# A change to a kernel

A Trainium2 kernel in raw Bass. Each change is traced through the code before it is run; then its result is given, and at the end why.

## The inputs

From the reference program:

~~~python
D_MODEL = 1024
BATCH = 1
SEQ = 256
DEPTH = 2
GRID_W = 64
CTX_LEN = 256
RMS_EPS = 1e-6
N_MOD = 9
FFN_HIDDEN = 2816
GM_GROUPS = 4
GM_WIDTH = 512
GM_CHUNK = 128
DN_HEADS = 4
DN_HEAD_DIM = 128
DN_WIDTH = DN_HEADS * DN_HEAD_DIM
DN_CONV = 5
DN_CHUNK = 64
MLA_HEADS = 8
MLA_NOPE = 64
MLA_ROPE = 32
MLA_QK = MLA_NOPE + MLA_ROPE
MLA_V = 64
MLA_WIDTH = MLA_HEADS * MLA_V
MLA_Q_LORA = 384
MLA_KV_LORA = 256
Q_BLOCK = 128
ROPE_BASE = 10000.0
N_BRANCH = 3
IN_SPLITS = (2 * GM_WIDTH, 3 * DN_WIDTH, DN_WIDTH, 4 * DN_HEADS, MLA_Q_LORA, MLA_KV_LORA + MLA_ROPE, N_BRANCH * D_MODEL)
IN_WIDTH = sum(IN_SPLITS)
kernel_name = 'hybrid_gmlp_deltanet_mla_prefix_dit'
_drawn_inputs = setup_inputs
def setup_inputs(seed: int = 0) -> dict:
    key = jax.random.key(seed)
    keys = iter(jax.random.split(key, 48))
    f32 = jnp.float32
    L, D = DEPTH, D_MODEL
    def nrm(shape, scale):
        return jax.random.normal(next(keys), shape, f32) * scale
    def gain(shape):
        return 1.0 + 0.05 * jax.random.normal(next(keys), shape, f32)
    dt = jnp.exp(jax.random.uniform(next(keys), (L, 2, DN_HEADS), f32, math.log(1e-3), math.log(1e-1)))
    a_log = jnp.log(jax.random.uniform(next(keys), (L, 2, DN_HEADS), f32, 1.0, 16.0))
    return {
        'x': nrm((BATCH, SEQ, D), 1.0),
        'c': nrm((BATCH, D), 1.0),
        'ctx': nrm((BATCH, CTX_LEN, D), 1.0),
        'c_ctx': nrm((D,), 1.0),
        'ada_w': nrm((L, D, N_MOD * D), D ** -0.5),
        'ada_b': nrm((L, N_MOD * D), 0.02),
        'ffn1_norm': gain((L, D)),
        'ffn1_w_gu': nrm((L, D, 2 * FFN_HIDDEN), D ** -0.5),
        'ffn1_w_down': nrm((L, FFN_HIDDEN, D), FFN_HIDDEN ** -0.5),
        'mix_norm': gain((L, D)),
        'w_in': nrm((L, D, IN_WIDTH), D ** -0.5),
        'gm_ln': gain((L, GM_WIDTH)),
        'gm_ws': nrm((L, GM_GROUPS, GM_CHUNK, GM_CHUNK), GM_CHUNK ** -0.5),
        'gm_bs': 1.0 + nrm((L, GM_GROUPS, GM_CHUNK), 0.1),
        'dn_conv': nrm((L, DN_CONV, 3 * DN_WIDTH), DN_CONV ** -0.5),
        'dn_a_log': a_log,
        'dn_dt_bias': jnp.log(jnp.expm1(dt)),
        'dn_out_norm': gain((L, DN_HEAD_DIM)),
        'mla_q_norm': gain((L, MLA_Q_LORA)),
        'mla_w_uq': nrm((L, MLA_Q_LORA, MLA_HEADS * MLA_QK), MLA_Q_LORA ** -0.5),
        'mla_kv_norm': gain((L, MLA_KV_LORA)),
        'mla_w_ukv': nrm((L, MLA_KV_LORA, MLA_HEADS * (MLA_NOPE + MLA_V)), MLA_KV_LORA ** -0.5),
        'mla_qk_norm_q': gain((L, MLA_QK)),
        'mla_qk_norm_k': gain((L, MLA_QK)),
        'w_branch_gm': nrm((L, GM_WIDTH, D), GM_WIDTH ** -0.5),
        'w_branch_dn': nrm((L, DN_WIDTH, D), DN_WIDTH ** -0.5),
        'w_branch_mla': nrm((L, MLA_WIDTH, D), MLA_WIDTH ** -0.5),
        'w_out': nrm((L, D, D), D ** -0.5),
        'ffn2_norm': gain((L, D)),
        'ffn2_w_gu': nrm((L, D, 2 * FFN_HIDDEN), D ** -0.5),
        'ffn2_w_down': nrm((L, FFN_HIDDEN, D), FFN_HIDDEN ** -0.5),
    }
def setup_inputs(seed=0):
    import zlib
    import numpy as np
    out = dict(_drawn_inputs(seed))
    spreads = {}
    factors = {'gm_ln': 3.185,
     'dn_out_norm': 3.54,
     'mla_q_norm': 8.0,
     'mla_kv_norm': 7.604,
     'mla_qk_norm_q': 8.0,
     'mla_qk_norm_k': 8.0}
    for name, (base, spread) in spreads.items():
        noise = np.random.default_rng([zlib.crc32(name.encode()), seed]).standard_normal(out[name].shape)
        drawn = base * np.exp(spread * noise) if base else spread * noise
        out[name] = jnp.asarray(drawn.astype(out[name].dtype))
    for name, factor in factors.items():
        out[name] = (out[name] * factor).astype(out[name].dtype)
    return out
~~~

## The kernel

This version passes the check below. Parts that the changes do not touch are left out, as marked.

~~~python
from contextlib import ExitStack
import numpy as np
import concourse.bass as bass
from concourse import mybir
F32 = mybir.dt.float32
F32R = mybir.dt.float32r
ACT = mybir.ActivationFunctionType
ALU = mybir.AluOpType
AX = mybir.AxisListType
P = 128
D = 1024
DC = D // P
SEQ = 256
CTX = 256
T = SEQ + CTX
DEPTH = 2
FFN = 2816
FC = FFN // P
# ... lines 19 to 21 left out
HEADS = 4
MH = 8
NOPE = 64
ROPE = 32
QK = NOPE + ROPE
# ... lines 27 to 31 left out
UNIT = 256
PANEL = 8 * UNIT
RING = 3
# ... lines 35 to 59 left out
    def put(name, a, rows=slice(0, P)):
# ... lines 61 to 80 left out
    half = ROPE // 2
# ... lines 82 to 94 left out
    def half(a):
        if pending:
            out.append(np.concatenate([pending.pop(), a.reshape(P, -1)], axis=1))
        else:
            pending.append(a.reshape(P, -1))
# ... lines 100 to 103 left out
        for part in parts:
# ... lines 105 to 113 left out
    def std(w, c0):
        chunk(w, c0)
        chunk(w, c0 + P)
# ... lines 117 to 120 left out
    def ffn(l, f, carry):
        gu, down = inp[f"ffn{f + 1}_w_gu"][l], inp[f"ffn{f + 1}_w_down"][l]
        a = ADA_FIRST
        for i in range(FC // 2):
            for main in (2 * i * P, FFN + 2 * i * P):
                std(gu, main)
                if carry is not None:
                    ada(carry, a)
                    a += 1
        for g in range(4):
            for s in range(3):
                std(down[s * D:(s + 1) * D], 2 * g * P)
                if carry is not None and (3 * g + s) % 2 == 0:
                    ada(carry, a)
                    a += 1
        assert carry is None or a == ADA_PANELS
# ... lines 137 to 149 left out
        last = np.zeros((D, UNIT), np.float32)
# ... lines 151 to 186 left out
        def put(name, a, rows=slice(0, P)):
# ... lines 188 to 206 left out
    both = [np.concatenate([inp["ada_b"][l], inp["ffn1_norm"][l], inp["mix_norm"][l], inp["ffn2_norm"][l]])
            for l in range(DEPTH)]
# ... lines 209 to 216 left out
    def ffn(l, f, carry):
        a = ADA_FIRST
        start[l, "gu", f] = len(out)
        for i in range(FC):
            out.append("split")
            if carry is not None:
                ada(carry, a)
                a += 1
        start[l, "down", f] = len(out)
        for q in range(12):
            out.append("split")
            if carry is not None and q % 2 == 0:
                ada(carry, a)
                a += 1
# ... lines 231 to 249 left out
KINDS, START, ADA_AT = panel_kinds()
# ... lines 251 to 254 left out
    def add(key, who):
        number[key] = len(owner)
        owner.append(who)
# ... lines 258 to 302 left out
def backbone(nc, wts, par_d, cst_d, mod_d, x_d, c_d, out_d):
    number, owner, counts = product_owners()
    split_before = np.cumsum([0] + [k == "split" for k in KINDS]).tolist()
    with ExitStack() as ctx:
        def sb(name, shape, dt=F32):
            return ctx.enter_context(nc.sbuf_tensor(name, shape, dt))
        def sem(name):
            return ctx.enter_context(nc.semaphore(name))
# ... lines 311 to 314 left out
        u_hi = sb("u_hi", [P, DC, T], F32R)
        u_lo = sb("u_lo", [P, DC, T], F32R)
        sq = sb("sq", [P, 4, T])
        rt = sb("rt", [P, 2, T])
        par = sb("par", [P, NPAR])
        cst = sb("cst", [P, NCST])
        cond = sb("cond", [P, DC, 2])
        cond32 = sb("cond32", [P, DC, 32])
        ada_turned = sb("ada_turned", [P, 256])
        mod_par = sb("mod_par", [P, DEPTH, 96])
# ... lines 325 to 330 stand in the diff
        def at(name, slot, n, dt=F32):
            return nc.alloc_sbuf_tensor_at(name, [P, n, T], dt, offset=base + slot * SLOT)
        h_hi = at("hidden_hi", 0, FC, F32R)
        h_lo = at("hidden_lo", FC, FC, F32R)
# ... lines 335 to 338 left out
        m_hi = at("m_hi", 0, DC, F32R)
        m_lo = at("m_lo", DC, DC, F32R)
# ... lines 341 to 368 left out
        S = view(16, 2)
# ... lines 370 to 407 left out
        eps = small[:, 228:229]
        out_eps, query_eps = small[:, 229:230], small[:, 230:231]
        key_norm, inverse = [small[:, a:a + 16].rearrange("p (t c) -> p t c", c=HEADS) for a in (240, 192)]
        out_root = small[:, 192:208].rearrange("p (c t) -> p c t", c=HEADS)
        bank = [ctx.enter_context(nc.psum_tensor(f"bank{i}", [P, 512], F32)) for i in range(8)]
        def C(name, rows=slice(0, P)):
# ... lines 414 to 418 left out
        ident, ones = C("ident"), C("ones")
# ... lines 420 to 434 left out
        u_rounded = sem("u_rounded")
# ... lines 436 to 441 left out
        y_rest_ready = sem("y_rest_ready")
        m_rounded = sem("m_rounded")
        cond_ready = sem("cond_ready")
        cond_zeroed = sem("cond_zeroed")
# ... lines 446 to 455 stand in the diff
        gmv_stats_ready = sem("gmv_stats_ready")
        gmv_root_ready = sem("gmv_root_ready")
        ya_ready = sem("ya_ready")
        borders_zeroed = sem("borders_zeroed")
# ... lines 460 to 518 left out
        m_rest_ready = sem("m_rest_ready")
# ... lines 520 to 526 left out
        class Steps:
            def __init__(self, eng, s):
                self.eng, self.s, self.n = eng, s, 0
            def __call__(self, ins):
                ins.then_inc(self.s, 1)
                self.n += 1
# ... lines 533 to 556 stand in the diff
        ROOTED = [0, 4 + 2 * 4]
        TURNED = [0, 2 * 4 + 2 * 4]
        def halves(nt):
            return [(0, slice(0, SEQ)), (1, slice(SEQ, T))][:nt // SEQ]
        def count_after(q, who):
            return counts[who][q + 1]
        def wait_drained(eng, key):
            q = number[key] if isinstance(key, tuple) else key
            eng.wait_ge(drained[owner[q]], count_after(q, owner[q]))
        def wait_product(eng, key):
            eng.wait_ge(product_made, number[key] + 1)
        def bank_of(key):
            return bank[number[key] % 4]
# ... lines 570 to 573 left out
        BEFORE, BEHIND = [LOW, HIGH], [HIGH, LOW]
# ... lines 575 to 581 left out
        class Splits:
# ... lines 583 to 593 left out
            def upto(self, n):
                while self.n < len(SPLITS) and SPLITS[self.n] < n:
                    self.next()
        @block.sync
        def _(sp):
# ... lines 599 to 615 left out
        def _(pool):
# ... lines 617 to 621 left out
            for l in range(DEPTH):
# ... lines 623 to 627 left out
                for j in range(4):
# ... lines 629 to 640 left out
                    for d in range(2):
                        rows = BEFORE[d]
# ... lines 643 to 648 left out
                        pool.tensor_tensor(beside[rows, :, :], beside[rows, :, :], factor,
                                           ALU.mult).then_inc(beside_ready[d], 1)
        @block.scalar
        def _(act):
            step = Steps(act, act_step)
            def round_panel(n, sb):
                for part in range(2):
                    b = 2 * sb + part
                    if part == 0:
                        act.wait_ge(panel_in[n % RING], 16 * (n // RING + 1))
                    if b >= HALVES:
# ... lines 660 to 697 stand in the diff
                h0 = FC * (2 * l + f)
                def pair(i):
                    def rounded(c):
                        act.wait_ge(drained["v"], v0 + 2 * i + c + 1)
                        act.activation(h_hi[:, 2 * i + c, 0:w], sg[:, c, 0:w], ACT.Copy).then_inc(hidden_rounded, 1)
                    def gate(c):
                        act.wait_ge(product_made, q0 + 1 + 4 * i + c)
                        if i:
                            act.wait_ge(hidden_ready, h0 + 2 * i + c - 1)
                        act.activation(sg[:, c, 0:w], bank[(q0 + c) % 4][:, 0:w], ACT.Silu).then_inc(drained["a"], 1)
                    splits.next()
                    gate(0)
                    gate(1)
                    splits.next()
                    rounded(0)
                    rounded(1)
                splits.upto(START[l, "gu", f] + 1)
                for i in range(FC // 2):
                    pair(i)
                splits.past((l, "down", f), 22)
            act.wait_ge(cond_in, 16)
            step(act.activation(cond[:, :, :], cond[:, :, :], ACT.Silu))
            step.wait()
# ... lines 721 to 726 left out
            for l in range(DEPTH):
                w = width(l)
                nt = w // P
# ... lines 730 to 738 stand in the diff
                    wait_product(act, (l, "gmu", c))
                    act.activation(ya[:, c, 0:w], bank_of((l, "gmu", c))[:, 0:w],
                                   ACT.Gelu_apprx_tanh).then_inc(drained["a"], 1)
                for p in range(2):
                    splits.upto(START[l, "gmv"] + p + 2)
                    for t in range(nt):
                        wait_product(act, (l, "gmv", p, t))
                        act.activation(gv[:, t, p * UNIT:(p + 1) * UNIT], bank_of((l, "gmv", p, t))[:, 0:UNIT],
                                       ACT.Gelu_apprx_tanh).then_inc(drained["a"], 1)
                act.wait_ge(gmv_stats_ready, l + 1)
                act.activation(lnr[:, 0:nt], mv[:, 0:nt, 1], ACT.Sqrt, bias=eps[:, :]).then_inc(gmv_root_ready, 1)
# ... lines 750 to 754 left out
                def latent_root(n, dst, tiles, size):
                    act.wait_ge(latent_summed, 2 * l + n + 1)
                    act.activation(dst[:, 0:tiles], bank[7][:, 4 * n:4 * n + tiles], ACT.Sqrt, bias=eps[:, :],
                                   scale=1.0 / size).then_inc(latent_rooted, 1)
# ... lines 759 to 773 left out
                def token_tile(key, n, scale, cols, dst):
# ... lines 775 to 777 left out
                    act.activation(sq[:, n % 4, 0:cols], bank_of(key)[:, 0:cols], ACT.Square,
                                   scale=scale).then_inc(tok_squared, 1)
# ... lines 780 to 948 left out
                for j in range(4):
# ... lines 950 to 966 left out
                    for d in range(2):
                        rows, cols = BEFORE[d], BEHIND[d]
# ... lines 969 to 987 left out
                act.activation(out_root[:, :, 0:nt], bank[4][:, 0:16].rearrange("p (c t) -> p c t", c=HEADS)[:, :, 0:nt], ACT.Sqrt,
                               bias=out_eps, scale=1.0 / P).then_inc(outs_rooted, 1)
# ... lines 990 to 992 left out
                for pair in range(DC // 2):
                    h0 = pair * 9
                    for b in range(3):
                        for c in range(2):
# ... lines 997 to 1001 left out
                            act.activation(sig[:, 2 * b + c, 0:w], bank_of(key)[:, 0:w],
                                           ACT.Sigmoid).then_inc(drained["a"], 1)
# ... lines 1004 to 1006 left out
                    for b in range(3):
                        splits.past((l, "merge"), h0 + 6 + b)
                    for c in range(2):
                        act.wait_ge(m_added, DC * l + 2 * pair + c + 1)
# ... lines 1011 to 1017 stand in the diff
            class Weights:
                def __init__(self):
                    self.n, self.part = 0, 0
                    self.release, self.left, self.following = None, None, None
# ... lines 1022 to 1042 left out
                def half(self, width=P):
                    if self.part == 0:
                        self.skip()
                    n, part = self.n, self.part
                    assert KINDS[n] == "split"
                    sb = split_before[n]
                    self.part = 1 - part
                    if part == 0:
                        pe.wait_ge(first_rest_ready, sb + 1)
                        self.left = self.release
                        self.release = None
                    else:
                        pe.wait_ge(panel_left[n % RING], n // RING + 1)
                        self.n += 1
                        self.left = None
                    self.following = None
                    b = 2 * sb + part
                    self.owed, self.unreported, self.count = self.unreported, 1, 0
                    return [x[:, b % HALVES, :].rearrange("p (k n) -> p k n", n=width) for x in (w_hi, w_lo)]
# ... lines 1062 to 1079 left out
            weights = Weights()
            def free_bank(key):
                q = number[key]
                if q >= 4:
                    wait_drained(pe, q - 4)
# ... lines 1085 to 1089 left out
            def split_matmul(out, lhs, rhs, start, stop):
                for n, (a, b) in enumerate(((0, 0), (1, 0), (0, 1))):
                    last = weights.used(pe.matmul(out, lhs[a], rhs[b], start=start and n == 0, stop=stop and n == 2))
                return last
# ... lines 1094 to 1109 left out
            def ada_sums(l, n):
# ... lines 1111 to 1113 left out
                conditions = ada_conditions(l, n)
                for s in range(conditions):
                    total = ada_home(l, n)[s].rearrange("p a (j n) -> p (a j) n", n=256)
                    for j in range(4):
# ... lines 1118 to 1131 stand in the diff
                    free_bank(key)
                    for k in range(DC):
                        if ready is not None:
                            pe.wait_ge(ready, base + k + 1)
                        last = split_matmul(bank_of(key)[:, 0:w], [x[:, k, :] for x in w2],
# ... lines 1137 to 1162 stand in the diff
                    pair(i)
                    if carry is not None and i % 2:
                        ada_sums(carry, 2 + i // 2)
                hid = (h_hi, h_lo)
                for g in range(4):
                    for s in range(3):
                        for c in range(2):
                            w2 = weights.half()
                            key = (l, "down", f, 2 * g + c)
                            if g == 0 and c == 0:
# ... lines 1173 to 1178 stand in the diff
                            if s == 2:
                                last.then_inc(product_made, 1)
                            if carry is not None and (g, s, c) in ((1, 0, 1), (3, 2, 0)):
                                ada_sums(carry, 7 if g == 1 else 8)
            pe.wait_ge(cond_ready, 1)
# ... lines 1184 to 1202 stand in the diff
                        w2 = weights.half(UNIT)
                        for t in range(nt):
                            key = (l, "gmv", p, t)
                            if part == 0:
# ... lines 1207 to 1211 left out
                            if part == 1:
                                last.then_inc(product_made, 1)
# ... lines 1214 to 1471 left out
                for i in range(HEADS):
                    pe.wait_ge(outs_squared, HEADS * l + i + 1)
                    for t in range(nt):
                        total = bank[4][:, 4 * i + t:4 * i + t + 1]
# ... lines 1476 to 1478 left out
                def spread_root(i):
# ... lines 1480 to 1482 left out
                    for t in range(nt):
                        last = pe.matmul(bank[5 + i % 2][:, t * P:(t + 1) * P], out_root[:, i, t:t + 1].to_broadcast([P, P]),
                                         ident, start=True, stop=True)
                    last.then_inc(outs_spread, 1)
                for gq in range(4):
# ... lines 1488 to 1495 left out
                    for b in range(3):
                        w2 = weights.half(UNIT)
                        if gq == 0:
                            pe.wait_ge(y_rest_ready, 3 * (l + 1))
                        for c in range(2):
                            key = (l, "branch", 2 * gq + c, b)
                            free_bank(key)
                            for k in range(4):
                                last = split_matmul(bank_of(key)[:, 0:w], [x[:, k, c * P:(c + 1) * P] for x in w2],
                                                    [x[b][:, k, 0:w] for x in (y_hi, y_lo)], k == 0, k == 3)
# ... lines 1506 to 1516 stand in the diff
            tt, ts, stt = dve.tensor_tensor, dve.tensor_scalar, dve.scalar_tensor_tensor
            ada_panels = iter([n for n, kind in enumerate(KINDS) if kind == "ada"] + [N_PANELS])
            ada_of = {at: key for key, at in ADA_AT.items()}
            next_ada = next(ada_panels)
            def ada_products(at):
# ... lines 1522 to 1526 left out
                dve.wait_ge(panel_in[at % RING], 16 * (at // RING + 1))
                panel = ring[:, at % RING * PANEL:(at % RING + 1) * PANEL].rearrange("p (k a t) -> p k a t", k=2, a=2)
                conditions = ada_conditions(l, n)
                made = [None, None]
# ... lines 1531 to 1533 left out
                for kk in range(2):
                    k = 2 * i + kk
                    for s in range(conditions):
                        total = ada_home(l, n)[s]
# ... lines 1538 to 1550 left out
                else:
                    last.then_inc(panel_left[at % RING], 1)
            def rest_of_panel(n, sb):
# ... lines 1554 to 1557 left out
                for part in range(2):
                    b = 2 * sb + part
                    dve.wait_ge(weights_rounded, b + 1)
                    tt(w_lo[:, b % HALVES, :], half_source(n % RING, part),
# ... lines 1562 to 1579 stand in the diff
                    last = tt(total, total, fresh, ALU.add)
                    if k < DC - 2:
# ... lines 1582 to 1616 stand in the diff
                    at = ADA_AT[l, UNIT_PANELS * n + UNIT_PANELS - 1]
                    dve.wait_ge(panel_left[at % RING], at // RING + 1)
                else:
                    dve.wait_ge(ada_summed, unit - 1)
                dve.transpose(ada_turned[:, :], bank[7 - unit % 2][:, 0:256]).then_inc(ada_read, 1)
                dve.wait_ge(ada_read, unit + 1)
                m = mods[:, l, n * DC:(n + 1) * DC, :]
                step(tt(m, ada_turned[:, :].rearrange("p (c s) -> p c s", s=32)[:, :, 0:2],
                        mod_par[:, l, n * DC:(n + 1) * DC].unsqueeze(2).to_broadcast([P, DC, 2]), ALU.add))
                step.wait()
                i, what = divmod(n, 3)
                if what == 1:
                    step(stt(scales[:, l, i, :, :], m, 1.0,
                             mod_par[:, l, 72 + i * DC:72 + (i + 1) * DC].unsqueeze(2).to_broadcast([P, DC, 2]),
                             ALU.add, ALU.mult))
                    step.wait()
                elif n in (2, 8):
# ... lines 1634 to 1648 stand in the diff
                h0 = FC * (2 * l + f)
                def pair(i):
                    def up(c):
                        dve.wait_ge(product_made, q0 + 4 * i + 3 + c)
                        dve.wait_ge(drained["a"], a0 + 2 * i + c + 1)
                        tt(sg[:, c, 0:w], sg[:, c, 0:w], bank[(q0 + 2 + c) % 4][:, 0:w],
                           ALU.mult).then_inc(drained["v"], 1)
                    def rest(c):
                        dve.wait_ge(hidden_rounded, h0 + 2 * i + c + 1)
                        tt(h_lo[:, 2 * i + c, 0:w], sg[:, c, 0:w], h_hi[:, 2 * i + c, 0:w].bitcast(F32),
                           ALU.subtract).then_inc(hidden_ready, 1)
# ... lines 1660 to 1663 left out
                    rest(1)
                splits.upto(START[l, "gu", f] + 1)
                for i in range(FC // 2):
# ... lines 1667 to 1679 stand in the diff
            def rope(dst, src, tmp, cos, sin):
                n = src.shape[1]
                def table(x):
# ... lines 1683 to 1687 left out
                if dst is src:
                    step.wait()
                step(tt(dst, src, table(cos), ALU.mult))
                step.wait()
                return tt(dst, dst, tmp, ALU.add)
# ... lines 1693 to 1708 stand in the diff
                for t in range(nt):
                    wait_drained(dve, (l, "gmv", 1, t))
                    step(dve.bn_stats(stats, gv[:, t, :]))
                    step.wait()
                    step(dve.bn_aggr(mv[:, t, :], stats))
                    step.wait()
# ... lines 1715 to 1717 left out
                step.wait()
# ... lines 1719 to 2007 left out
                for pair in range(DC // 2):
                    h0 = pair * 9
                    splits.past((l, "merge"), h0 + 5)
                    for b in range(3):
                        splits.past((l, "merge"), h0 + 6 + b)
                        for c in range(2):
# ... lines 2014 to 2019 left out
                            if b:
                                wait_drained(dve, key)
                                last = tt(m, m, mtmp[:, c, 0:w], ALU.add)
                                if b == 1:
                                    step(last)
                                    step.wait()
                                else:
                                    last.then_inc(m_added, 1)
                    for c in range(2):
                        j = 2 * pair + c
                        dve.wait_ge(m_rounded, DC * l + j + 1)
                        tt(m_lo[:, j, 0:w], macc[:, c, 0:w], m_hi[:, j, 0:w].bitcast(F32),
                           ALU.subtract).then_inc(m_rest_ready, 1)
                    if pair % 2 and l + 1 < DEPTH:
                        modulations(l + 1, pair // 2)
# ... lines 2035 to 2045 stand in the diff
    from concourse.bass_utils import run_bass_kernel_spmd
    inp = {k: np.asarray(v) for k, v in inputs.items()}
    arrays = {
# ... lines 2049 to 2061 left out
~~~

## The check

Each version is built for the chip and then run in the instruction-level simulator with its race detector on. The run must end, and the outputs must be finite and agree with the reference within bounds. A version can fail by a data race, a semaphore race, a deadlock, NaN or inf, wrong values, a read of memory that it has not written, or a refusal by the build. The simulator fills memory that was never written with NaN and refuses most reads of bytes that still belong to an earlier tile.

## Change 1, to the kernel above

~~~diff
--- before.py
+++ after.py
@@ -325,6 +325,7 @@
         mods = sb("mods", [P, DEPTH, 72, 2])
         scales = sb("scales", [P, DEPTH, 3, DC, 2])
         small = sb("small", [P, 256])
+        norm_roots = sb("norm_roots", [P, 8])
         SLOT = T * 4
         base = -(-nc.sbuf_base // 32) * 32
         sb("arena", [P, 48 * T])
@@ -446,10 +447,14 @@
         mods_ready = sem("mods_ready")
         product_made = sem("product_made")
         drained = {"a": sem("drained_by_act"), "v": sem("drained_by_dve")}
-        squares = sem("squares")
-        summed = sem("summed")
-        roots = sem("roots")
-        root_used = sem("root_used")
+        partial_ready = sem("partial_ready")
+        first_made = sem("first_made")
+        first_residual = sem("first_residual")
+        last_squared = sem("last_squared")
+        tokens_summed = sem("tokens_summed")
+        tokens_rooted = sem("tokens_rooted")
+        tokens_inverted = sem("tokens_inverted")
+        tokens_spread = sem("tokens_spread")
         chunk_scaled = sem("chunk_scaled")
         u_rest_ready = sem("u_rest_ready")
         gmv_normed = sem("gmv_normed")
@@ -533,24 +538,35 @@
                 return self.n
             def wait(self, n=None):
                 self.eng.wait_ge(self.s, self.n if n is None else n)
-        def unit_plan():
-            plan, n, m = {}, 0, 0
-            def add(key, k):
-                nonlocal n, m
-                plan[key] = (n, m, k)
-                n += 1
-                m += k
+        def norm_parts():
+            parts, first = {}, {}
+            n = 0
             for l in range(DEPTH):
-                add((l, "norm", 0), 2)
-                add((l, "norm", 1), 2)
-                add((l, "norm", 2), 2)
-            return plan
-        units = unit_plan()
+                for i in range(3):
+                    both = [(0, slice(0, SEQ)), (1, slice(SEQ, T))]
+                    if l + 1 == DEPTH and i == 2:
+                        parts[l, i] = [both[:1]]
+                    elif l == i == 0:
+                        parts[l, i] = [both]
+                    else:
+                        parts[l, i] = [both[:1], both[1:]]
+                    first[l, i] = n
+                    n += len(parts[l, i])
+            return parts, first
+        PARTS, PART_AT = norm_parts()
+        SUM, LAST, FRESH_SQUARE = 0, 1, 2
+        def part_of(l, i, part):
+            cols = slice(PARTS[l, i][part][0][1].start, PARTS[l, i][part][-1][1].stop)
+            tiles = (cols.stop - cols.start) // P
+            return PART_AT[l, i] + part, cols, bank[4 + part], norm_roots[:, 4 * part:4 * part + tiles], tiles
+        def split_norms_before(l, i):
+            return sum(len(PARTS[key]) > 1 for key in PARTS if key < (l, i))
+        def norm_items(l, i):
+            return [(part, k) for part in range(len(PARTS[l, i])) for k in range(DC)]
         def ada_conditions(l, n):
             return 1 if l + 1 == DEPTH and n >= 5 else 2
         def ada_home(l, n):
             return ADA_SUMS["merge" if l and n < 2 else "ffn"]
-        units_width = {(l, "norm", i): T if i < 2 or l + 1 < DEPTH else SEQ for l in range(DEPTH) for i in range(3)}
         def width(l):
             return T if l + 1 < DEPTH else SEQ
         SQUARED = [0, 4 + 2 * 4]
@@ -660,38 +676,35 @@
                         act.wait_ge(half_used, b - HALVES + 1)
                     act.activation(w_hi[:, b % HALVES, :], half_source(n % RING, part), ACT.Copy).then_inc(weights_rounded, 1)
             splits = Splits(round_panel)
-            def square(key, k, src, rows=slice(0, P), w=T, buf=sq):
-                n, m, _ = units[key]
-                m += k
-                if m >= 4:
-                    act.wait_ge(summed, m - 3)
-                act.activation(buf[rows, m % 4, 0:w], src, ACT.Square).then_inc(squares, 1)
-            def root(key, size, w=T, rows=slice(0, P)):
-                n, m, k = units[key]
-                act.wait_ge(summed, m + k)
-                if n >= 2:
-                    act.wait_ge(root_used, n - 1)
-                act.activation(rt[rows, n % 2, 0:w], bank[4 + n % 2][rows, 0:w], ACT.Sqrt, bias=eps[rows, :],
-                               scale=1.0 / size).then_inc(roots, 1)
-            def norm(l, i, w, h_key):
-                n, m, _ = units[(l, "norm", i)]
-                if h_key is not None:
-                    wait_drained(act, h_key + (DC - 1,))
-                act.wait_ge(squares, m + 1)
-                square((l, "norm", i), 1, h[:, DC - 1, 0:w], w=w)
-                root((l, "norm", i), D, w)
+            def norm(l, i, h_key):
+                def square(part):
+                    q, cols, _, _, _ = part_of(l, i, part)
+                    if part + 1 < len(PARTS[l, i]):
+                        act.wait_ge(first_residual, split_norms_before(l, i) + 1)
+                    elif h_key is not None:
+                        wait_drained(act, h_key + (DC - 1,))
+                    act.wait_ge(tokens_summed, PART_AT[l, i])
+                    act.activation(sq[:, LAST, cols], h[:, DC - 1, cols], ACT.Square).then_inc(last_squared, 1)
+                def root(part):
+                    q, _, sums, roots, tiles = part_of(l, i, part)
+                    act.wait_ge(tokens_summed, q + 1)
+                    act.activation(roots, sums[:, 0:tiles], ACT.Sqrt, bias=eps[:, :], scale=1.0 / D).then_inc(tokens_rooted, 1)
+                act.activation(norm_roots[:, 7:8], eps, ACT.Sqrt)
+                square(0)
+                root(0)
                 act.wait_ge(mods_ready, UNITS * l + 3 * i + 2)
-                for k in range(DC):
-                    if k == 1 and l == i == 0:
+                for n, (part, k) in enumerate(norm_items(l, i)):
+                    if l == i == 0 and n == 1:
                         splits.upto(START[0, "gu", 0] + 1)
-                    if k < DC - 1:
-                        act.wait_ge(chunk_scaled, (3 * l + i) * (DC - 1) + k + 1)
-                    else:
-                        act.wait_ge(root_used, n + 1)
-                    for s, cols in halves(w):
+                    act.wait_ge(chunk_scaled, DC * PART_AT[l, i] + n + 1)
+                    for c, cols in PARTS[l, i][part]:
                         last = act.activation(u_hi[:, k, cols], sq[:, k % 4, cols], ACT.Identity,
-                                              bias=mods[:, l, 3 * i * DC + k, s:s + 1])
+                                              bias=mods[:, l, 3 * i * DC + k, c:c + 1])
                     last.then_inc(u_rounded, 1)
+                    if len(PARTS[l, i]) > 1 and n == 1:
+                        square(1)
+                    elif len(PARTS[l, i]) > 1 and n == 3:
+                        root(1)
             def ffn(l, f, w):
                 q0 = number[(l, "g", f, 0)]
                 v0 = counts["v"][q0]
@@ -730,9 +743,9 @@
                 if l:
                     wait_drained(act, (l - 1, "out", DC - 1))
                     act.dma_start(par[:, :], par_d[:, l * NPAR:(l + 1) * NPAR]).then_inc(par_in, 16)
-                norm(l, 0, T, (l - 1, "down", 1) if l else None)
+                norm(l, 0, (l - 1, "down", 1) if l else None)
                 ffn(l, 0, T)
-                norm(l, 1, T, (l, "down", 0))
+                norm(l, 1, (l, "down", 0))
                 for c in range(GMC):
                     if c % 2 == 0:
                         splits.upto(START[l, "gmu"] + c // 2 + 2)
@@ -1011,7 +1024,7 @@
                         act.activation(m_hi[:, 2 * pair + c, 0:w], macc[:, c, 0:w], ACT.Copy).then_inc(m_rounded, 1)
                 for p in range(4):
                     splits.upto(START[l, "out"] + p + 2)
-                norm(l, 2, w, (l, "out"))
+                norm(l, 2, (l, "out"))
                 ffn(l, 1, w)
         @block.tensor
         def _(pe):
@@ -1118,14 +1131,35 @@
                         last = pe.matmul(bank[7 - unit % 2][32 * j:32 * j + 32, 0:256], C("pick")[:, 32 * s:32 * s + 32],
                                          total[:, j, :], start=s == 0, stop=s == conditions - 1)
                 last.then_inc(ada_summed, 1)
-            def sums(key, w=T, buf=sq):
-                n, m, count = units[key]
-                if n >= 2:
-                    pe.wait_ge(roots, n - 1)
-                for k in range(count):
-                    pe.wait_ge(squares, m + k + 1)
-                    pe.matmul(bank[4 + n % 2][:, 0:w], ones, buf[:, (m + k) % 4, 0:w],
-                              start=k == 0, stop=k == count - 1).then_inc(summed, 1)
+            def sums(l, i, part):
+                q, cols, total, _, tiles = part_of(l, i, part)
+                pe.wait_ge(chunk_scaled, DC * PART_AT[l, i])
+                pe.wait_ge(partial_ready, 3 * l + i + 1)
+                pe.wait_ge(last_squared, q + 1)
+                for t in range(tiles):
+                    for slot in (SUM, LAST):
+                        last = pe.matmul(total[:, t:t + 1], sq[:, slot, cols.start + t * P:cols.start + (t + 1) * P], ones[:, 0:1],
+                                         start=slot == SUM, stop=slot == LAST)
+                last.then_inc(tokens_summed, 1)
+            def spread(l, i, part):
+                q, cols, out, roots, tiles = part_of(l, i, part)
+                pe.wait_ge(tokens_inverted, q + 1)
+                for t in range(tiles):
+                    last = pe.matmul(out[:, cols.start + t * P:cols.start + (t + 1) * P], roots[:, t:t + 1].to_broadcast([P, P]),
+                                     ident, start=True, stop=True)
+                last.then_inc(tokens_spread, 1)
+            def last_product(key, w2, src, chunks, norm_key):
+                l, i = norm_key
+                start_inside = any(start for _, _, start, _ in chunks)
+                for part in range(2):
+                    cols = part_of(l, i, part)[1]
+                    for n, (k, kw, start, stop) in enumerate(chunks):
+                        if part and n == len(chunks) // 2:
+                            sums(l, i, 0)
+                        last = split_matmul(bank_of(key)[:, cols], [x[:, kw, :] for x in w2], [x[:, k, cols] for x in src],
+                                            start, stop and (part or start_inside))
+                    last.then_inc(product_made if part else first_made, 1)
+                spread(l, i, 0)
             def std(keys, w, src, ready, base):
                 for c, key in enumerate(keys):
                     w2 = weights.half()
@@ -1137,26 +1171,39 @@
                                             [x[:, k, 0:w] for x in src], k == 0, k == DC - 1)
                     ready = None
                     last.then_inc(product_made, 1)
-            def streamed(outs, w, src, ready, base):
+            def streamed(outs, parts, src, ready, base, between=None):
                 for c, w2 in enumerate(weights.both()):
                     outs[c] = (outs[c], w2)
-                for k in range(DC):
-                    pe.wait_ge(ready, base + k + 1)
-                    for out, w2 in outs:
-                        last = split_matmul(out, [x[:, k, :] for x in w2], [x[:, k, 0:w] for x in src], k == 0,
-                                            k == DC - 1)
-                        if k == DC - 1:
-                            last.then_inc(product_made, 1)
+                for part, cols in enumerate(parts):
+                    for k in range(DC):
+                        pe.wait_ge(ready, base + DC * part + k + 1)
+                        for out, w2 in outs:
+                            last = split_matmul(out[:, cols], [x[:, k, :] for x in w2], [x[:, k, cols] for x in src], k == 0,
+                                                k == DC - 1)
+                            if k == DC - 1 and part == len(parts) - 1:
+                                last.then_inc(product_made, 1)
+                        if between is not None and part == 0:
+                            between(k)
+            def normed(keys, l, i):
+                for key in keys:
+                    free_bank(key)
+                n = len(PARTS[l, i])
+                def second_part(k):
+                    if n > 1 and k == 1:
+                        sums(l, i, 1)
+                    elif n > 1 and k == 4:
+                        spread(l, i, 1)
+                streamed([bank_of(key) for key in keys], [part_of(l, i, part)[1] for part in range(n)], u, u_rest_ready,
+                         DC * PART_AT[l, i], second_part)
             u = (u_hi, u_lo)
-            def ffn(l, f, w, carry, ready_base):
+            def ffn(l, f, w, carry):
+                following = (l, 1) if f == 0 else (l + 1, 0) if l + 1 < DEPTH else None
                 h0 = FC * (2 * l + f)
                 def pair(i):
                     for part in range(2):
                         keys = [(l, "gu"[part], f, 2 * i + c) for c in range(2)]
                         if i == 0 and part == 0:
-                            for key in keys:
-                                free_bank(key)
-                            streamed([bank_of(key)[:, 0:w] for key in keys], w, u, u_rest_ready, ready_base)
+                            normed(keys, l, 2 * f)
                         else:
                             std(keys, w, u, None, 0)
                 for i in range(FC // 2):
@@ -1173,6 +1220,9 @@
                                 pe.wait_ge(hidden_ready, h0 + min(8 * s + 8, FC))
                             if s == 0:
                                 free_bank(key)
+                            if following is not None and (g, s, c) == (3, 2, 1):
+                                last_product(key, w2, hid, [(k, k - 8 * s, False, k == FC - 1) for k in range(8 * s, FC)], following)
+                                continue
                             for k in range(8 * s, min(8 * s + 8, FC)):
                                 last = split_matmul(bank_of(key)[:, 0:w], [x[:, k - 8 * s, :] for x in w2],
                                                     [x[:, k, 0:w] for x in hid], k == 0, k == FC - 1)
@@ -1184,19 +1234,16 @@
             for p in range(RING):
                 ada(0, p)
             pe.wait_ge(inputs_in, 16 * 2)
-            sums((0, "norm", 0))
+            sums(0, 0, 0)
             for p in range(RING, ADA_FIRST):
                 ada(0, p)
+                if p == RING:
+                    spread(0, 0, 0)
             for l in range(DEPTH):
                 w = width(l)
                 nt = w // P
-                if l:
-                    sums((l, "norm", 0))
-                ffn(l, 0, T, 0 if l == 0 else None, (3 * l) * DC)
-                sums((l, "norm", 1))
-                for c in range(2):
-                    free_bank((l, "gmu", c))
-                streamed([bank_of((l, "gmu", c))[:, 0:w] for c in range(2)], w, u, u_rest_ready, (3 * l + 1) * DC)
+                ffn(l, 0, T, 0 if l == 0 else None)
+                normed([(l, "gmu", 0), (l, "gmu", 1)], l, 1)
                 std([(l, "gmu", 2), (l, "gmu", 3)], w, u, None, 0)
                 for p in range(2):
                     for part in range(2):
@@ -1506,11 +1553,19 @@
                             last.then_inc(product_made, 1)
                 for c in range(2):
                     free_bank((l, "out", c))
-                streamed([bank_of((l, "out", c))[:, 0:w] for c in range(2)], w, (m_hi, m_lo), m_rest_ready, DC * l)
-                for p in range(1, 4):
+                streamed([bank_of((l, "out", c)) for c in range(2)], [slice(0, w)], (m_hi, m_lo), m_rest_ready, DC * l)
+                for p in range(1, 3):
                     std([(l, "out", 2 * p), (l, "out", 2 * p + 1)], w, (m_hi, m_lo), None, 0)
-                sums((l, "norm", 2), w)
-                ffn(l, 1, w, l + 1 if l + 1 < DEPTH else None, (3 * l + 2) * DC)
+                std([(l, "out", 6)], w, (m_hi, m_lo), None, 0)
+                if len(PARTS[l, 2]) > 1:
+                    w2 = weights.half()
+                    free_bank((l, "out", 7))
+                    last_product((l, "out", 7), w2, (m_hi, m_lo), [(k, k, k == 0, k == DC - 1) for k in range(DC)], (l, 2))
+                else:
+                    std([(l, "out", 7)], w, (m_hi, m_lo), None, 0)
+                    sums(l, 2, 0)
+                    spread(l, 2, 0)
+                ffn(l, 1, w, l + 1 if l + 1 < DEPTH else None)
         @block.vector
         def _(dve):
             step = Steps(dve, dve_step)
@@ -1562,18 +1617,11 @@
                        w_hi[:, b % HALVES, :].bitcast(F32), ALU.subtract).then_inc(
                            panel_left[n % RING] if part else first_rest_ready, 1)
             splits = Splits(rest_of_panel)
-            def reciprocal_root(key, w=T, rows=slice(0, P)):
-                n = units[key][0]
-                r = rt[rows, n % 2, 0:w]
-                dve.wait_ge(roots, n + 1)
-                step(dve.reciprocal(r, r))
-                step.wait()
-                return r
-            def square_sum(key, k, w):
-                n, m, _ = units[key]
-                total, fresh = sq[:, m % 4, 0:w], sq[:, (m + 2) % 4, 0:w]
-                if k == 0 and m:
-                    dve.wait_ge(summed, m)
+            def square_sum(l, i, k):
+                w = PARTS[l, i][-1][-1][1].stop
+                total, fresh = sq[:, SUM, 0:w], sq[:, FRESH_SQUARE, 0:w]
+                if k == 0:
+                    dve.wait_ge(tokens_summed, PART_AT[l, i])
                 step(tt(total if k == 0 else fresh, h[:, k, 0:w], h[:, k, 0:w], ALU.mult))
                 step.wait()
                 if k:
@@ -1582,35 +1630,48 @@
                         step(last)
                         step.wait()
                     else:
-                        last.then_inc(squares, 1)
-            def norm(l, i, w):
-                n = units[(l, "norm", i)][0]
-                r = reciprocal_root((l, "norm", i), w)
+                        last.then_inc(partial_ready, 1)
+            def norm(l, i, second_residual=None):
+                base = DC * PART_AT[l, i]
+                items = norm_items(l, i)
+                def inverse(part):
+                    q, _, _, roots, _ = part_of(l, i, part)
+                    dve.wait_ge(tokens_rooted, q + 1)
+                    dve.reciprocal(roots, roots).then_inc(tokens_inverted, 1)
+                def scaled(n):
+                    part, k = items[n]
+                    q, _, r, _, _ = part_of(l, i, part)
+                    if k == 0:
+                        dve.wait_ge(tokens_spread, q + 1)
+                    elif k >= 4:
+                        dve.wait_ge(u_rest_ready, base + n - 3)
+                    for c, cols in PARTS[l, i][part]:
+                        last = stt(sq[:, k % 4, cols], h[:, k, cols], scales[:, l, i, k, c:c + 1], r[:, cols], ALU.mult, ALU.mult)
+                    last.then_inc(chunk_scaled, 1)
+                def rest(n):
+                    part, k = items[n]
+                    dve.wait_ge(chunk_scaled, base + n + 1)
+                    dve.wait_ge(u_rounded, base + n + 1)
+                    for c, cols in PARTS[l, i][part]:
+                        last = stt(u_lo[:, k, cols], sq[:, k % 4, cols], mods[:, l, 3 * i * DC + k, c:c + 1],
+                                   u_hi[:, k, cols].bitcast(F32), ALU.add, ALU.subtract)
+                    last.then_inc(u_rest_ready, 1)
+                inverse(0)
                 if l == i == 0:
                     modulations(0, 0)
                     modulations(0, 1)
-                def rest(k):
-                    dve.wait_ge(u_rounded, (3 * l + i) * DC + k + 1)
-                    for s, cols in halves(w):
-                        last = stt(u_lo[:, k, cols], sq[:, k % 4, cols], mods[:, l, 3 * i * DC + k, s:s + 1],
-                                   u_hi[:, k, cols].bitcast(F32), ALU.add, ALU.subtract)
-                    last.then_inc(u_rest_ready, 1)
-                for k in range(DC + 1):
-                    if 4 <= k < DC:
-                        dve.wait_ge(u_rest_ready, (3 * l + i) * DC + k - 3)
-                    if k < DC:
-                        for s, cols in halves(w):
-                            last = stt(sq[:, k % 4, cols], h[:, k, cols], scales[:, l, i, k, s:s + 1], r[:, cols],
-                                       ALU.mult, ALU.mult)
-                        last.then_inc(chunk_scaled if k < DC - 1 else root_used, 1)
-                    if k >= 1:
-                        if k < DC:
-                            dve.wait_ge(chunk_scaled, (3 * l + i) * (DC - 1) + k)
-                        else:
-                            dve.wait_ge(root_used, n + 1)
-                        rest(k - 1)
-                    if k == 1 and l == i == 0:
-                        splits.upto(START[0, "gu", 0] + 1)
+                for n in range(len(items) + 1):
+                    if n < len(items):
+                        scaled(n)
+                    if n:
+                        rest(n - 1)
+                    if n == 1:
+                        if l == i == 0:
+                            splits.upto(START[0, "gu", 0] + 1)
+                        if second_residual is not None:
+                            second_residual()
+                    elif n == 3 and len(PARTS[l, i]) > 1:
+                        inverse(1)
             def modulations(l, n):
                 unit = UNITS * l + n
                 if unit < 2:
@@ -1634,15 +1695,25 @@
                     step(ts(m, m, 0.5, None, ALU.mult))
                     step.wait()
                 dve.sem_inc(mods_ready, 1)
-            def residual(key, l, i, j, w, norm_key):
+            def residual(key, l, i, j, w, following):
+                def add(parts):
+                    for s, cols in parts:
+                        last = stt(h[:, j, cols], bank_of(key)[:, cols], mods[:, l, (3 * i + 2) * DC + j, s:s + 1],
+                                   h[:, j, cols], ALU.mult, ALU.add)
+                    return last
+                def second():
+                    wait_product(dve, key)
+                    add(PARTS[following][1]).then_inc(drained["v"], 1)
+                if following is not None and len(PARTS[following]) > 1 and j == DC - 1:
+                    dve.wait_ge(first_made, split_norms_before(*following) + 1)
+                    add(PARTS[following][0]).then_inc(first_residual, 1)
+                    return second
                 wait_product(dve, key)
-                for s, cols in halves(w):
-                    last = stt(h[:, j, cols], bank_of(key)[:, cols], mods[:, l, (3 * i + 2) * DC + j, s:s + 1],
-                               h[:, j, cols], ALU.mult, ALU.add)
-                last.then_inc(drained["v"], 1)
-                if norm_key is not None and j < DC - 1:
+                add(halves(w)).then_inc(drained["v"], 1)
+                if following is not None and j < DC - 1:
                     wait_drained(dve, key)
-                    square_sum(norm_key, j, units_width[norm_key])
+                    square_sum(*following, j)
+                return None
             def ffn(l, f, w, carry):
                 q0 = number[(l, "g", f, 0)]
                 a0 = counts["a"][q0]
@@ -1667,13 +1738,14 @@
                     pair(i)
                     if carry is not None and i % 2:
                         modulations(carry, 2 + i // 2)
-                following = (l, "norm", 1) if f == 0 else (l + 1, "norm", 0) if l + 1 < DEPTH else None
+                following = (l, 1) if f == 0 else (l + 1, 0) if l + 1 < DEPTH else None
                 for j in range(DC):
                     g, c = divmod(j, 2)
                     splits.past((l, "down", f), 6 * g + 4 + c)
                     if carry is not None and j == 2:
                         modulations(carry, 7)
-                    residual((l, "down", f, j), l, 0 if f == 0 else 2, j, w, following)
+                    second = residual((l, "down", f, j), l, 0 if f == 0 else 2, j, w, following)
+                return second
             def paired(ap):
                 pairs = ap.rearrange("p h (b e m) -> p h b e m", b=2, e=2)
                 return [pairs[:, :, :, e, :] for e in (1, 0)], [pairs[:, :, :, e, :] for e in (0, 1)]
@@ -1693,16 +1765,19 @@
             for k in range(DC - 1):
                 if k % 4 == 0:
                     dve.wait_ge(x_in[k // 4], 16 * 4)
-                square_sum((0, "norm", 0), k, T)
+                square_sum(0, 0, k)
             dve.wait_ge(inputs_in, 16 * 2)
+            second = None
             for l in range(DEPTH):
                 w = width(l)
                 nt = w // P
-                norm(l, 0, T)
-                ffn(l, 0, T, 0 if l == 0 else None)
+                norm(l, 0, second)
+                if l:
+                    modulations(l, 8)
+                second = ffn(l, 0, T, 0 if l == 0 else None)
+                norm(l, 1, second)
                 if l == 0:
                     modulations(0, 8)
-                norm(l, 1, T)
                 for n in range(START[l, "gmu"], START[l, "low"]):
                     splits.upto(n + 2)
                 dve.wait_ge(par_in, 16 * (l + 1))
@@ -2035,11 +2110,9 @@
                 for j in range(DC):
                     if j % 2 == 0:
                         splits.upto(START[l, "out"] + j // 2 + 2)
-                    residual((l, "out", j), l, 1, j, w, (l, "norm", 2))
-                norm(l, 2, w)
-                ffn(l, 1, w, l + 1 if l + 1 < DEPTH else None)
-                if l + 1 < DEPTH:
-                    modulations(l + 1, 8)
+                    second = residual((l, "out", j), l, 1, j, w, (l, 2))
+                norm(l, 2, second)
+                second = ffn(l, 1, w, l + 1 if l + 1 < DEPTH else None)
 _NAMES = ("wts", "par", "cst", "mod", "x", "c")
 def kernel(**inputs):
     import concourse.bacc as bacc
~~~

### Trace

1. Hunks in order.
- Adds `norm_roots` [P,8] fp32 and eight semaphores; removes `squares`, `summed`, `roots`, `root_used`.
- `norm_parts` and `part_of` split norms into column halves, with banks 4+part and sq slots 0, 1, 2.
- ACT `norm`: square, root, a dummy Sqrt into `norm_roots[:, 7:8]`, rounding per item; calls updated.
- PE: `sums`, `spread`, `last_product`, `streamed` by parts, `normed`; these are hooked into ffn, the prologue, gmu and out.
- DVE: `square_sum`, `norm`, `residual` with a deferred `second`; `modulations(.., 8)` moved.

2. Plan. (0,0) has 1 part at q=0; (0,1) q=1,2; (0,2) q=3,4; (1,0) q=5,6; (1,1) q=7,8; (1,2) has 1 part at q=9. The roots use columns 0:4 for (0,0), 0:2 for part 0 and 4:6 for part 1. Column 7 belongs to the dummy alone. `split_norms_before` gives 0, 1, 2, 3 for the four split norms, one `first_made` and one `first_residual` each. `chunk_scaled`, `u_rounded` and `u_rest_ready` gain 8 per part, matching `DC * PART_AT`.

3. The dummy Sqrt, its read of `eps`. `act.activation(norm_roots[:, 7:8], eps, ACT.Sqrt)` stands first in `norm`, before any wait. The old first read of `eps` came after `act.wait_ge(squares, ..)` and `summed`. Before the new read, ACT's printed waits are `cond_in` and its own step. The line that writes `eps` and lines 721 to 726 are left out, so this question stays open and carries some risk.

4. The dummy Sqrt, its write. It carries no `then_inc` and writes the same four bytes six times. Does anything order write n before write n+1? The next ACT instruction, `square(0)`, increments `last_squared`; PE waits on it and increments `tokens_summed`, and ACT waits on that in `root(0)`. The Trainium skill (PSUM — Partial Sum Buffer) states that the ScalarE queue is strict FIFO, and the chain through the later instruction lies between the two writes. Nobody reads the bytes.

5. Slot LAST against DVE's earlier readers. `square(0)` of (0,1) writes `sq[:, 1, 0:256]`; the last reader was `rest` k=5 of (0,0). ACT has since waited on `first_residual`, incremented by a far later DVE instruction. `square(1)` writes columns 256:512 at n=1, while part 0 items touch only 0:256. The accesses are disjoint.

6. `scaled` overwriting SUM and LAST. For part 0, k=0 waits on `tokens_spread >= q+1`, and the spread follows `sums` on PE, so the sum reads are complete. Part 1, k=0 (n=8) waits likewise on spread(1), issued after sums(1). For k>=4, `u_rest_ready >= base+n-3` covers `rest(n-4)`, which waited on `u_rounded`: at n=4 base+1, at n=15 base+12. Items 9 to 11 write columns that part 0's items do not touch, and item 8's wait stands before them. `square_sum` k=0 of the next norm overwrites slot 0 after `wait_drained(dve, key)` on a later DVE instruction.

7. Banks 4 and 5. `sums` writes `bank[4][:, 0:tiles]`; each column's group opens with start and closes before the next, so cleared bits do no harm. ACT reads after `tokens_summed`. `spread` overwrites after `tokens_inverted`, which follows `tokens_rooted`. The next norm's `sums` waits on `chunk_scaled >= DC * PART_AT`, covering every earlier DVE read. In `sums(l, i, 1)` bank 5 is written while DVE reads bank 4, a different bank. Other uses of banks 4 and 5 in left-out lines precede products that the chain waits on, as far as printed.

8. `last_product`: the product bank. Part 0 ends with `first_made`. DVE then runs `add(PARTS[following][0])`, which reads `bank_of(key)[:, 0:256]` after waiting only on `first_made`. PE goes on without a wait into part 1 and writes `bank_of(key)[:, 256:512]`, the same bank and all four quadrants. For (0, down, 0, 7), s=2 gives chunks k=16..21, six chunks. At part 1, n=0, 1, 2 are issued at once, nine matmuls of 256 columns. `sums(l, i, 0)` comes only at n=3, and its wait on `last_squared` depends on `first_residual`. So nothing orders matmuls n=0..2 against the DVE read. The Trainium skill (PSUM — Partial Sum Buffer) states that two engines on one bank and quadrant at once collide even at disjoint columns, with wrong data for the reader. The bytes are disjoint, but the bank is shared, and the overlap is what the change is built to produce. This is a PSUM bank conflict, first met at the end of layer 0's first FFN.

9. Accumulation flags there. In down, `start` is False throughout and the bits were set by s=0 and s=1, so both halves accumulate; `stop` is held back until part 1. The DVE read falls inside an open group, and hardware allows that when synchronised. In out, part 1's start clears bits after part 0 has finished, and the data stays. In `streamed` the same holds for part 1 at k=0.

10. Deadlock in a split norm, (0,1). PE sums(0) needs `partial_ready >= 2` (given at j=6) and `last_squared >= 2` (ACT waits on `first_residual >= 1`, `tokens_summed >= 1`). PE finishes part 1, then spread(0) waits on inverse(0), DVE's next step. DVE runs scaled 0 and 1, rest 0, then `second`, whose product is already made. ACT at n=1 runs `square(1)`, which waits on that drain. PE at k=1 needs rest(1), then sums(1). ACT `root(1)` at n=3 needs `chunk_scaled` base+4, given by scaled(3) before `inverse(1)`. PE k=4 needs rest(4), which comes after inverse(1). No cycle appears. `free_bank` in `normed` takes q-4 for the two keys after down 7, namely down 4 and 5, already drained.

11. Moved `modulations(.., 8)`. In layer 0 it now follows `norm(0, 1)`; its transpose of bank 7 or 6 must precede later PE use of those banks, and those lines are left out. `modulations(1, 8)` follows `norm(1, 0)`, and ACT's wait `mods_ready >= UNITS*l+3i+2` at (1,0) needs only two units of layer 1. The order of units is unchanged.

12. Prologue. `spread(0,0,0)` waits on inverse(0), which DVE issues before `modulations(0, 0)`, so the chain closes. The broadcast lhsT form matches `spread_root`, fp32 [P,P] from SBUF against `ident`, output 128 columns within one bank.

13. Weighing. Counts, slots and deadlock checks close. The `eps` read and the moved modulation rest on unseen lines. The certain finding in the printed lines is step 8: DVE reads the product bank while PE writes its other half, with no semaphore between them. Disjoint bytes leave a chance that it goes unflagged, but by the bank rule the forecast is a data race in the form of a PSUM bank conflict.

Verdict before the run: it fails with a data race (chance of passing: 35 in 100).

### Result

The version failed with a data race.

~~~text
PsumBankConflict: PSUM bank conflict (core 0): DVE READ(bank3) and the earlier PE WRITE(bank3) both use PSUM bank 3, partitions 0-31, and nothing orders them: the earlier instruction is PE instruction #1725 and engine DVE is only synchronized with PE instructions through #1716.
Prior Instruction I-6040 :  PE Matmult out=[dt.float32@bank3_set+256:[[512, 128], [1, 256]]] in=[dt.float32r@hidden_lo_50_set+9472:[[11264, 128], [1, 256]], dt.float32r@w_hi_set+1280:[[3072, 128], [1, 128]]] start_tensor_calc=False stop_tensor_calc=False tile_size=(128, 128) tile_position=(0, 0) 
Current Instruction I-20094 : DVE TensorScalarPtr wait:S[first_made]>=1 out=[dt.float32@h_set+3584:[[4096, 128], [1, 256]]] in=[dt.float32@bank3_set:[[512, 128], [1, 256]], dt.float32@mods_set+46:[[288, 128], [1, 1]], dt.float32@h_set+3584:[[4096, 128], [1, 256]]] op0=AluOpType.mult reverse0=False op1=AluOpType.add reverse1=False apply_transpose=False is_tensor_scalar_addr=False is_scalar_tensor_tensor=True is_tensor_tensor_scan=False negate_second_output=False  update:S[first_residual]++1
~~~

## Trying a fix

Step 8 found it: PE #1725, reading `hidden_lo` at +9472 (k=18, part 1), writes bank3 while DVE, synchronized through #1716, reads bank3 behind `first_made`. PE must wait for `first_residual` before part 1; in `last_product` that covers the down and out callers.

~~~diff
--- before.py
+++ after.py
@@ -1154,4 +1154,6 @@
                 for part in range(2):
                     cols = part_of(l, i, part)[1]
+                    if part:
+                        pe.wait_ge(first_residual, split_norms_before(l, i) + 1)
                     for n, (k, kw, start, stop) in enumerate(chunks):
                         if part and n == len(chunks) // 2:
~~~

The DVE read of part 0 now completes before PE writes the bank again, at all four split norms. The new wait needs only `first_made`, already issued, and `sums(l, i, 0)` depended on `first_residual` anyway, so a cycle is unlikely. Squaring and rooting can still overlap part 1. The left-out weight-release lines, the read inside an open accumulation group, and later uses of banks 4 and 5 remain risks. Chance of passing: 80 in 100.

The patched version stopped with an error in the simulator.

~~~text
RuntimeError: Attempt to read from psum tensor bank3 but that data is in the middle of an accumulation group. 
~~~

### A second try, on top of the first

The added wait was reached and the bank conflict is gone; it had hidden a second fault. The new message names bank3. In the last down product, s=0 opens one group over all 512 columns. `last_product` withholds `stop` from part 0, because `start_inside` is False there, so DVE reads `bank_of(key)[:, 0:256]` after `first_made` while that group is open. This repair is to close part 0's group without closing part 1's. Each half therefore needs its own bank from its first matmul. Part 1 can use `bank[5]`: `normed` has already waited for the previous norm's reads, and `sums(l, i, 1)` follows `second` through `last_squared`. Both callers of `last_product` use these banks, `second` reads the new one, and the first try's wait becomes unnecessary.

~~~diff
--- before.py
+++ after.py
@@ -562,4 +562,7 @@
         def split_norms_before(l, i):
             return sum(len(PARTS[key]) > 1 for key in PARTS if key < (l, i))
+        def product_homes(key, following):
+            found = [part_of(*following, part) for part in range(2)]
+            return [(bank_of(key), found[0][1]), (found[1][2], found[1][1])]
         def norm_items(l, i):
             return [(part, k) for part in range(len(PARTS[l, i])) for k in range(DC)]
@@ -1151,14 +1154,12 @@
             def last_product(key, w2, src, chunks, norm_key):
                 l, i = norm_key
-                start_inside = any(start for _, _, start, _ in chunks)
+                homes = product_homes(key, norm_key)
                 for part in range(2):
-                    cols = part_of(l, i, part)[1]
-                    if part:
-                        pe.wait_ge(first_residual, split_norms_before(l, i) + 1)
+                    out, cols = homes[part]
                     for n, (k, kw, start, stop) in enumerate(chunks):
                         if part and n == len(chunks) // 2:
                             sums(l, i, 0)
-                        last = split_matmul(bank_of(key)[:, cols], [x[:, kw, :] for x in w2], [x[:, k, cols] for x in src],
-                                            start, stop and (part or start_inside))
+                        last = split_matmul(out[:, cols], [x[:, kw, :] for x in w2], [x[:, k, cols] for x in src],
+                                            start, stop)
                     last.then_inc(product_made if part else first_made, 1)
                 spread(l, i, 0)
@@ -1226,7 +1227,11 @@
                                 last_product(key, w2, hid, [(k, k - 8 * s, False, k == FC - 1) for k in range(8 * s, FC)], following)
                                 continue
+                            homes = [(bank_of(key), slice(0, w))]
+                            if following is not None and (g, c) == (3, 1):
+                                homes = product_homes(key, following)
                             for k in range(8 * s, min(8 * s + 8, FC)):
-                                last = split_matmul(bank_of(key)[:, 0:w], [x[:, k - 8 * s, :] for x in w2],
-                                                    [x[:, k, 0:w] for x in hid], k == 0, k == FC - 1)
+                                for out, cols in homes:
+                                    last = split_matmul(out[:, cols], [x[:, k - 8 * s, :] for x in w2],
+                                                        [x[:, k, cols] for x in hid], k == 0, k == FC - 1)
                             if s == 2:
                                 last.then_inc(product_made, 1)
@@ -1699,12 +1704,12 @@
                 dve.sem_inc(mods_ready, 1)
             def residual(key, l, i, j, w, following):
-                def add(parts):
+                def add(parts, out=bank_of(key)):
                     for s, cols in parts:
-                        last = stt(h[:, j, cols], bank_of(key)[:, cols], mods[:, l, (3 * i + 2) * DC + j, s:s + 1],
+                        last = stt(h[:, j, cols], out[:, cols], mods[:, l, (3 * i + 2) * DC + j, s:s + 1],
                                    h[:, j, cols], ALU.mult, ALU.add)
                     return last
                 def second():
                     wait_product(dve, key)
-                    add(PARTS[following][1]).then_inc(drained["v"], 1)
+                    add(PARTS[following][1], part_of(*following, 1)[2]).then_inc(drained["v"], 1)
                 if following is not None and len(PARTS[following]) > 1 and j == DC - 1:
                     dve.wait_ge(first_made, split_norms_before(*following) + 1)
~~~

Part 0 starts and stops in its product bank, and part 1 does the same in bank 5, so DVE reads a closed group in a bank that PE has left. `product_made`, `first_made` and drain counts are unchanged. Risks are the left-out matmul counting in `weights.used`, which now sees twice the calls at s=0 and s=1, and left-out uses of bank 5 before the out product. Both look benign. Chance of passing: 77 in 100.

The patched version passed the check.

The pass, in the simulator and not on a chip, bears out separate banks with closed groups, and shows that with them the first try's wait was not needed. It cures both faults and keeps the overlap; it gives up full-width matmuls for down 7 at s=0 and s=1. "The added wait was reached" is not in the message. "Each half therefore needs its own bank from its first matmul" is too strong: DVE could add an earlier, closed partial. "Both look benign" guessed at left-out lines.

## Why change 1 failed

The deciding rule comes from the Trainium skill (PSUM — Partial Sum Buffer): two engines on one bank and 32-partition quadrant collide even at disjoint columns. Before the change, `residual` read only after `wait_product(dve, key)`, when the whole product was made. A chip would likely be harmed, since that page reports status 1004 and wrong data for colliding readers (not run).

The second fault has its own rule: the simulator refuses a read of PSUM data whose accumulation group has not been stopped, even when a semaphore orders the read. The same page says that hardware allows a synchronised read of a partial sum, so this refusal is the check's and shows no wrong value on a chip. The old `residual` met that rule too, because `product_made` followed the matmul with `stop`.

The trace in hindsight. Step 8 decided the first failure, and its lead from `first_made` to the unordered matmuls held. The result settles the doubt in step 13: disjoint bytes in one bank are flagged. Step 9 saw that `stop` was held back and passed the read by the hardware's rule, but the simulator refused it once the bank conflict was gone; the check's rule had to be weighed as well. The patched version leaves the dummy Sqrt and the moved `modulations(.., 8)` untouched and passes, so the doubts of steps 3 and 11 did not trip the check. Steps 3, 7 and 11 rested on left-out lines and said so.

To carry over. When a product is split by columns so that another engine can read the first half early, check two things: whether PE keeps writing the second half into the same PSUM bank with no wait on that read, since the guard is by bank and quadrant, not by address; and, for this check, whether the half's accumulation group is stopped before the read.
